# A change to a kernel

A Trainium2 kernel in raw Bass. Each change is traced through the code before it is run; then its result is given, and at the end why.

## The inputs

From the reference program:

~~~python
D_MODEL = 1024
BATCH = 1
SEQ = 512
DEPTH = 1
CHUNK = 64
BAND_PREV = 8
BAND = (BAND_PREV + 1) * CHUNK
REL_CLIP = 256
N_REL = REL_CLIP + CHUNK
W_A = D_MODEL // 2
HEAD_A = 64
H_A = W_A // HEAD_A
W_B = D_MODEL // 2
HEAD_B = 64
H_B = W_B // HEAD_B
DECAY_LORA = 64
A_LORA = 64
GATE_LORA = 128
D_FF = 4 * D_MODEL
ATT_COLS = 3 * W_A
RWKV_COLS = 3 * W_B + DECAY_LORA + A_LORA + GATE_LORA
GATE_COLS = 2 * D_MODEL
IN_COLS = ATT_COLS + RWKV_COLS + GATE_COLS
RMS_EPS = 1e-6
GN_EPS = HEAD_B * 1e-5
NEG_INF = -1e30
DEPTH_2 = 2
N_EVEN = (DEPTH_2 + 1) // 2
N_ODD = DEPTH_2 // 2
MIX_WIDTH = D_MODEL
HALF = MIX_WIDTH // 2
ML_HEADS = 4
ML_HD = HALF // ML_HEADS
ML_CHUNK = 64
FOX_HEADS = 8
FOX_HD = HALF // FOX_HEADS
FOX_QBLOCK = 128
SSM_HEADDIM = 64
SSM_HEADS = HALF // SSM_HEADDIM
SSM_GROUPS = 2
SSM_HPG = SSM_HEADS // SSM_GROUPS
SSM_STATE = 128
SSM_CONV = 4
SSM_CHUNK = 128
SSM_CONV_CH = HALF + 2 * SSM_GROUPS * SSM_STATE
POOL_WINDOWS = (2, 4, 8, 16)
FFN_CONV = 3
def setup_inputs(seed=0):
    out = dict(first_inputs(seed))
    for name, value in second_inputs(seed + 1).items():
        if name != "x":
            out[name + "_2"] = value
    return out
def setup_inputs(seed=0):
    import zlib
    import numpy as np
    out = dict(_drawn_inputs(seed))
    spreads = {}
    factors = {'ev_ml_norm_2': 8.0,
     'od_conv_b_2': 8.0,
     'od_d_skip_2': 8.0,
     'od_ssm_norm_2': 8.0,
     'od_pool_b_2': 8.0,
     'od_pool_scale_2': 2.824,
     'ffn_conv_b_2': 6.562}
    for name, (base, spread) in spreads.items():
        noise = np.random.default_rng([zlib.crc32(name.encode()), seed]).standard_normal(out[name].shape)
        drawn = base * np.exp(spread * noise) if base else spread * noise
        out[name] = __import__('jax').numpy.asarray(drawn.astype(out[name].dtype))
    for name, factor in factors.items():
        out[name] = (out[name] * factor).astype(out[name].dtype)
    return out
~~~

## The kernel

This version passes the check below. Parts that the changes do not touch are left out, as marked.

~~~python
from contextlib import ExitStack
import numpy as np
import concourse.bass as bass
from concourse import mybir
F32 = mybir.dt.float32
F32R = mybir.dt.float32r
BF16 = mybir.dt.bfloat16
I32 = mybir.dt.int32
ALU = mybir.AluOpType
ACT = mybir.ActivationFunctionType
AX_X = mybir.AxisListType.X
P = 128
T = 512
NT = T // P
# ... lines 15 to 19 left out
HD = 64
ML_HEADS = 4
# ... lines 22 to 33 left out
RWKV_ORDER = (12, 13, 4, 5, 6, 7, 0, 1, 2, 3, 8, 9, 10, 11)
EARLY_GATES = tuple((m, j) for m in range(3, 8) for j in range(2))
# ... lines 36 to 69 left out
    at, out = 0, {}
# ... lines 71 to 74 left out
class Signal:
    def __init__(self, sem):
        self.sem, self.base = sem, 0
    def at(self, n):
        return self.base + n
    def close(self, n):
        self.base += n
class Chain:
    def __init__(self, sem):
        self.sem, self.n = sem, 0
# ... lines 85 to 96 left out
        self.block, self.loaded, self.highs, self.lows, self.used = 0, 0, 0, 0, 0
# ... lines 98 to 105 left out
    def free(self, ins, signal=None, n=0):
# ... lines 107 to 115 left out
    def load(self, sp, upto=None):
# ... lines 117 to 159 left out
    def close(self):
        for signal, n in self.counts:
            signal.close(n)
def network(nc, x_t, vectors, constants, rel_rev, stream, bias_line, bias_rows, gate_rows, out_t):
    n_units = stream.shape[0]
    ctx = ExitStack()
    with ctx:
        def sb(name, shape, dt=F32):
            return ctx.enter_context(nc.sbuf_tensor(name, shape, dt))
        def sem(name):
            return ctx.enter_context(nc.semaphore(name))
# ... lines 171 to 195 left out
        col = sb("col", [P, 128])
# ... lines 197 to 201 left out
        ps = ctx.enter_context(nc.psum_tensor("ps", [P, 8, T], F32))
# ... lines 203 to 205 left out
        def c(name, i=0, n=None, rows=P):
            a, m = con_cols[name]
            return con[0:rows, a + i:a + i + (m if n is None else n)]
        ident = c("ident")
        eps_of = {RMS_EPS: c("eps", 0, 1), LN_EPS: c("eps", 1, 1), GN_EPS: c("eps", 2, 1)}
        one = ones[:, 0:1]
# ... lines 212 to 222 left out
        tile_ready = Signal(sem("tile_ready"))
        tile_read = Signal(sem("tile_read"))
        read_act = Signal(sem("tile_read_act"))
        act_out = Signal(sem("act_out"))
        act_out2 = Signal(sem("act_out2"))
        dve_out = Signal(sem("dve_out"))
        dve_out2 = Signal(sem("dve_out2"))
        dve_out3 = Signal(sem("dve_out3"))
        high_out = Signal(sem("high_out"))
# ... lines 232 to 243 stand in the diff
        norm_dve = Signal(sem("norm_dve"))
        norm_pool = Signal(sem("norm_pool"))
        norm_high = Signal(sem("norm_high"))
        norm_low = Signal(sem("norm_low"))
        norm_low2 = Signal(sem("norm_low2"))
        keys_turned, keys_kept, falls_out = Signal(sem("keys_turned")), Signal(sem("keys_kept")), Signal(sem("falls_out"))
        states_out, first_out, offset_out = Signal(sem("states_out")), Signal(sem("first_out")), Signal(sem("offset_out"))
        side_pe, side_act, side_dve = Signal(sem("side_pe")), Signal(sem("side_act")), Signal(sem("side_dve"))
        V, S, TE, G = nc.vector, nc.scalar, nc.tensor, nc.gpsimd
        def bank(b, a=0, n=T, rows=slice(0, P)):
            return ps[rows, b, a:a + n]
# ... lines 255 to 306 left out
        def product(pe, n_tiles, n_k, rhs, read, before=None, beside=None, prior=None, late=None):
# ... lines 308 to 400 left out
        def in_pairs(dve, first, second, alone=None, n=KD):
# ... lines 402 to 608 left out
        def row_parts(tile, j):
            return w[0:PARTS, tile, 256 * j:256 * (j + 1)].bitcast(BF16)
        def split_rows(dve, rows, n, tile, j, rest, rounded, done=None):
            left, part = w[0:n, rest, :], w[0:n, rounded, 0:256].bitcast(BF16)
            src = rows
            for k in range(3):
                dve_chain.link(dve, V.tensor_copy(part, src))
                ins = V.tensor_copy(row_parts(tile, j)[32 * k:32 * k + n], part)
                if k == 2 and done is not None:
                    ins.then_inc(done.sem, 1)
                    continue
                if k < 2:
                    ins = V.tensor_tensor(left, src, part, ALU.subtract)
                dve_chain.link(dve, ins)
                src = left
        def one_hot(hd, n):
            return one_head[0:PARTS, hd:hd + 1].to_broadcast([PARTS, n])
# ... lines 626 to 803 left out
        def stage_band():
# ... lines 805 to 809 left out
            sums, negs = col[:, 64:96], col[:, 96:128]
# ... lines 811 to 994 left out
            side_pe.close(NT)
            side_dve.close(NT)
        R, K, VV, CW, CG = 0, 8, 12, 16, 17
        AA, KK, GG, EE, AT, BO = 26, 30, 34, 38, 42, 46
        LW, CM = (18, 19, 22, 23), (20, 21, 24, 25)
        def stage_rwkv_in():
            raw = w[:, EE:EE + 3, :].rearrange("p a t -> p (a t)")
            pads = [raw[:, 0:T + 1], raw[:, T + 8:2 * T + 9]]
            u0 = wts.block // UNIT
            norms = col[:, 64:96]
# ... lines 1005 to 1011 stand in the diff
            def beside_pe(pe, n):
                t = n - 3
                if 0 <= t < 4:
# ... lines 1015 to 1017 left out
                    pe.wait_ge(side_act.sem, side_act.at(ACT_LOW))
                    if t:
                        pe.wait_ge(act_out2.sem, act_out2.at(t))
                    for b, lhs, rhs in ((4, v("w2a2", t * P, P)[0:HD], w[0:HD, CW, :]),
                                        (5, v("w2a2", t * P, P)[HD:P], w[HD:P, CW, :]),
                                        (6, v("g2", t * P, P), w[:, CG, :])):
                        TE.matmul(bank(b), lhs, rhs, start=True, stop=True).then_inc(side_pe.sem, 1)
                elif n == 9:
                    pe.wait_ge(norm_dve.sem, norm_dve.at(1))
                    for t in range(4):
                        for i in range(NT):
                            for h in range(2):
                                at = 8 * t + 2 * i + h
# ... lines 1031 to 1042 stand in the diff
                act_chain.link(act, S.activation(w[0:HD, CW, :], w[0:HD, CW, :], ACT.Tanh))
                S.activation(w[:, CG, :], w[:, CG, :], ACT.Sigmoid).then_inc(side_act.sem, 1)
            def keys(act, t):
# ... lines 1046 to 1048 left out
            def rates_act(act, t):
                for j, (out, f, bias) in enumerate(((LW[t], ACT.Sigmoid, v("w0", t)),
                                                    (AA + t, ACT.Sigmoid, v("a0", t)),
                                                    (GG + t, ACT.Copy, 0.0))):
                    act.wait_ge(side_pe.sem, side_pe.at(3 * t + j + 1))
# ... lines 1054 to 1088 left out
            def decays(dve, t):
# ... lines 1090 to 1096 left out
                V.tensor_tensor(chunks, chunks, middles(t).unsqueeze(2).to_broadcast([P, NT, P]),
                                ALU.subtract).then_inc(side_dve.sem, 1)
            def bonus(dve, t):
                V.scalar_tensor_tensor(w[:, BO + t, :], w[:, R + t, :], v("r_k", t), w[:, K + t, :], ALU.mult,
                                       ALU.mult).then_inc(dve_out3.sem, 1)
            def decayed(dve, t):
                dve.wait_ge(side_act.sem, side_act.at(ACT_EXP + t))
                dve.wait_ge(dve_out3.sem, dve_out3.at(t + 1))
                V.tensor_tensor(w[:, K + t, :], w[:, K + t, :], w[:, LW[t], :], ALU.mult)
                return V.tensor_tensor(w[:, R + t, :], w[:, R + t, :], w[:, CM[t], :], ALU.mult)
            def directions(dve, t):
                kk, at = w[:, KK + t, :], w[:, AT + t, :]
                dve.wait_ge(side_act.sem, side_act.at(ACT_EXP + t))
                dve.wait_ge(dve_out2.sem, dve_out2.at(t + 2))
# ... lines 1111 to 1119 stand in the diff
                    dve_chain.link(dve, V.tensor_scalar(norms, norms, 1e-12, None, ALU.max))
                    V.reciprocal(norms, norms).then_inc(norm_dve.sem, 1)
# ... lines 1122 to 1126 left out
                if 6 <= n < 10:
                    bonus(dve, n - 6)
                if n in (8, 9):
                    decayed(dve, n - 8)
                if n == 10:
                    dve.wait_ge(side_pe.sem, side_pe.at(PE_SPREAD))
                    for t in range(4):
                        kk = w[:, KK + t, :]
                        V.tensor_tensor(kk, kk, bank(4 + t), ALU.mult).then_inc(dve_out2.sem, 1)
                    directions(dve, 0)
                    decayed(dve, 2)
                elif n == 11:
                    directions(dve, 1).then_inc(ready_out.sem, 1)
                    directions(dve, 2)
# ... lines 1141 to 1151 stand in the diff
                product(pe, 14, KD, of(xs), dve_out, beside=beside_pe)
            weight_programs(block, act=False)
            @block.scalar
            def _(act):
                act.wait_ge(dve_out2.sem, dve_out2.at(1))
# ... lines 1157 to 1166 left out
            def _(dve):
# ... lines 1168 to 1172 left out
                V.memset(pads[1][:, 0:1], 0.0).then_inc(dve_out2.sem, 1)
                dve.wait_ge(dve_out2.sem, dve_out2.at(1))
# ... lines 1175 to 1184 left out
            dve_out2.close(5)
            dve_out3.close(4)
# ... lines 1187 to 1193 stand in the diff
        UT, UF, XX, BK = (EE, EE + 3), (EE + 1, AA + 3), (EE + 2, AA + 2), (AA, AA + 1)
        VTOK = CG
        ZS = CW
        LAST = LEVELS - 1
        def stage_rwkv_chunks():
            z = w[:, ZS, :]
            pe_s = (pe_out, pe_out2)
            dve_s = (dve_out, dve_out2)
            act_s = (act_out, act_out2)
            PE_TURN, PE_JOIN, PE_CROSS, PE_G, PE_SA, PE_YZ = 4, 20, 21, 22, 23, 24
            DVE_U, DVE_M, DVE_JOIN, DVE_CROSS, DVE_Z = 1, 2, 13, 14, 15
            ACT_TOK, ACT_T, ACT_UD, ACT_G, ACT_SA, ACT_I, ACT_Y = 1, 2, 8, 9, 10, 11, 12
# ... lines 1206 to 1219 left out
            def wait_dve(eng, g, ch, n):
                wait(eng, dve_s, g, ch, n, DVE_Z)
            def wait_act(eng, g, ch, n):
                wait(eng, act_s, g, ch, n, ACT_Y)
# ... lines 1224 to 1227 left out
            def uu(g, i, rows):
                return w[rows, UT[g], 256 + i * HD:256 + (i + 1) * HD]
# ... lines 1230 to 1238 left out
                return z[:, 2 * g * HD:2 * (g + 1) * HD].rearrange("p (a d) -> p a d", d=HD)
            def uf(g, r, a):
# ... lines 1241 to 1247 stand in the diff
            u0 = wts.block // UNIT
            GATE_BANK = 3
# ... lines 1250 to 1260 left out
            def _(pe):
# ... lines 1262 to 1275 left out
                def token_major(g, ch):
                    if ch:
# ... lines 1278 to 1284 stand in the diff
                                               w[:, src + 2 * g + a, cols(ch)], ident)
                    ins.then_inc(pe_s[g].sem, 1)
                def pairs(first):
                    def step(g, ch):
                        if first == 2:
                            wait_act(pe, g, ch, ACT_TOK)
                        elif ch:
                            wait_act(pe, g, ch - 1, ACT_Y)
                            wait_dve(pe, g, ch - 1, DVE_Z)
                        for j, (left, right) in enumerate(((KK, AT), (KK, R), (K, AT), (K, R))):
                            for i in (first, first + 1):
# ... lines 1296 to 1299 left out
                    return step
                def turned_block(g, i, r):
# ... lines 1302 to 1309 stand in the diff
                def t_block(l, g, i, r):
                    o = home(g, r)
                    return TE.matmul(ps[r, 4 * g + 2, i * HD:(i + 1) * HD], uu(g, i, o), xx(g, i, o), start=False,
                                     stop=(l == LAST - 1), skip_group_check=True)
                def u_block(g, i, o):
                    return TE.matmul(ps[o, 4 * g, i * HD:(i + 1) * HD], xx(g, i, o), uu(g, i, o), start=True,
                                     stop=True)
# ... lines 1317 to 1328 stand in the diff
                        wait_dve(pe, g, ch, DVE_M)
                def level_x(l, g, ch):
                    ready_x(l, g, ch)
                    for i in range(4):
                        for r in (UPPER, LOWER):
                            ins = x_block(g, i, r)
                    ins.then_inc(pe_s[g].sem, 1)
                def level_t(l, g, ch):
                    wait_dve(pe, g, ch, dve_level(l, "x"))
                    for i in range(4):
                        for r in (UPPER, LOWER):
# ... lines 1340 to 1378 left out
                def right_state(g, ch):
                    wait_dve(pe, g, ch, dve_level(LAST - 1, "u"))
                    for i in range(4):
                        t, r, zt = state_of(g, i)
                        TE.matmul(right_out(g, i), w[r, AT + t, cols(ch)], twice(zt), start=(i < 2), stop=False,
                                  skip_group_check=True)
                def right_values(g):
                    for i in range(4):
                        ins = TE.matmul(right_out(g, i), n4(g, i, 2), twice(values_of(g, i)), start=False, stop=True,
                                        skip_group_check=True)
# ... lines 1389 to 1398 left out
                def output_state(g, ch):
                    wait_dve(pe, g, ch, DVE_JOIN)
                    for i in range(4):
                        t, r, zt = state_of(g, i)
                        TE.matmul(output_at(g, i), zt, w[r, R + t, cols(ch)], start=(i < 2), stop=False,
                                  skip_group_check=True)
                def output(g, ch):
                    wait_act(pe, g, ch, ACT_SA)
                    taken = [w[:, XX[g], 256 + i * HD:256 + (i + 1) * HD] for i in range(4)]
                    for i in range(4):
                        TE.matmul(output_at(g, i), taken[i], n4(g, i, 1), start=False, stop=False,
                                  skip_group_check=True)
                    for i in range(4):
                        TE.matmul(output_at(g, i), values_of(g, i), n4(g, i, 3), start=False, stop=True,
                                  skip_group_check=True)
# ... lines 1414 to 1421 left out
                for ch in range(NT):
                    if ch == 0:
                        pe.wait_ge(ready_out.sem, ready_out.at(1))
# ... lines 1425 to 1431 left out
                    for g in range(2):
                        pairs(2)(g, ch)
# ... lines 1434 to 1439 stand in the diff
                    for l in range(1, LAST):
                        level_t_x(l, 0, l, ch)
                        level_u(l, 0, ch)
                        if l < LAST - 1:
                            level_t_x(l, 1, l + 1, ch)
# ... lines 1445 to 1462 left out
            def _(dve):
                def masked(first):
                    def step(g, ch):
                        wait_pe(dve, g, ch, pe_pair(g, ch, first))
# ... lines 1467 to 1472 left out
                def unit_blocks(first):
                    def step(g, ch):
                        wait_pe(dve, g, ch, pe_pair(g, ch, first))
# ... lines 1476 to 1486 left out
                def decay_state(g, ch):
                    at = 16 + 8 * g + ch
                    before = col[:, at:at + 5:4].unsqueeze(2).to_broadcast([P, 2, HD])
# ... lines 1490 to 1496 left out
                def add_u(l):
                    def step(g, ch):
                        wait_pe(dve, g, ch, pe_level(l, "u"))
# ... lines 1500 to 1505 stand in the diff
                    V.tensor_copy(w[o, XX[g], 0:256], ps[o, 4 * g + 1, 0:256]).then_inc(dve_s[g].sem, 1)
                def cross(g, ch):
                    wait_pe(dve, g, ch, PE_CROSS)
                    V.tensor_copy(uf(g, UPPER, HD), four(ps[UPPER, 4 * g + 2, 0:256])).then_inc(dve_s[g].sem, 1)
                def next_state(g, ch):
                    zt = state(g)
                    at = 32 + 8 * g + ch
                    after = col[:, at:at + 5:4].unsqueeze(2).to_broadcast([P, 2, HD])
# ... lines 1514 to 1517 left out
                for g in range(2):
                    dve_chain.link(dve, V.tensor_copy(four(w[:, UT[g], UNITY]), wide(c("ident64"))))
                for ch in range(NT):
                    if ch == 0:
                        dve.wait_ge(zero_out.sem, zero_out.at(1))
                    unit_blocks(0)(0, ch)
# ... lines 1524 to 1530 stand in the diff
                    masked(2)(0, ch)
                    masked(2)(1, ch)
                    for l in range(1, LAST):
                        mask_x(l)(0, ch)
# ... lines 1535 to 1540 stand in the diff
                                wait_dve(dve, g, ch - 1, DVE_Z)
                            decay_state(g, ch)
                        add_u(l)(0, ch)
# ... lines 1544 to 1550 left out
            def _(act):
                def zero(ap):
                    n = ap.shape[-1]
                    return S.activation(ap, ones[:, 0:n], ACT.Copy, scale=0.0)
                def token_major(g, ch):
                    wait_pe(act, g, ch, pe_token(g, ch))
                    S.activation(w[:, BK[g], :], bank(4 * g), ACT.Copy)
                    S.activation(w[:, VTOK, g * 256:(g + 1) * 256], bank(4 * g + 1, 0, 256),
# ... lines 1559 to 1567 stand in the diff
                def diagonal(g, ch):
                    wait_dve(act, g, ch, dve_level(LAST - 1, "u"))
                    for r in (UPPER, LOWER):
                        ins = S.activation(uf(g, r, r.start), four(w[home(g, r), UT[g], UNITY]), ACT.Copy)
                    ins.then_inc(act_s[g].sem, 1)
                def right_side(g, ch):
# ... lines 1574 to 1578 left out
                    ins.then_inc(act_s[g].sem, 1)
                def taken_up(g, ch):
                    wait_pe(act, g, ch, PE_SA)
                    S.activation(w[:, XX[g], 256:512], bank(4 * g + 2, 0, 256), ACT.Copy).then_inc(act_s[g].sem, 1)
                def unity(g, ch):
                    S.activation(four(w[:, UT[g], UNITY]), wide(c("ident64")), ACT.Copy).then_inc(act_s[g].sem, 1)
                def output(g, ch):
                    wait_pe(act, g, ch, PE_YZ)
                    S.activation(w[:, YB + 2 * g:YB + 2 * g + 2, cols(ch)],
                                 bank(4 * g + 1, 0, 256).rearrange("p (a t) -> p a t", a=2),
                                 ACT.Copy).then_inc(act_s[g].sem, 1)
                def stage_half(ch):
                    if ch == 2:
                        act.wait_ge(norm_pool.sem, norm_pool.at(1))
                    elif ch == 3:
                        act.wait_ge(*row_done(FIRST_ROW))
                    act.wait_ge(tile_ready.sem, tile_ready.at(ch + 1))
                    S.activation(staged[:, STAGED_IN[ch], :], bank(GATE_BANK), ACT.Copy).then_inc(read_act.sem, 1)
                act.wait_ge(ready_out.sem, ready_out.at(1))
                zero(z[:, 0:256])
# ... lines 1599 to 1608 stand in the diff
                    if ch == 0:
                        for g in range(2):
                            zero(w[:, UF[g], :])
# ... lines 1612 to 1623 left out
            def _(pool):
                def sum_halves(j):
# ... lines 1626 to 1637 stand in the diff
                                 ).then_inc(row_done(FIRST_ROW + j)[0], 16)
# ... lines 1639 to 1646 stand in the diff
                act_s[g].close(ACT_Y * NT)
        def stage_merge():
            GA, MG = 24, 28
            SQS = 38
            norms = col[:, 64:96]
            by_head = c("same_head")[:, 0::HD]
# ... lines 1653 to 1760 left out
            def _(dve):
# ... lines 1762 to 1774 left out
                normed, bonus = [], []
# ... lines 1776 to 1814 left out
        def stage_linear(n_k, src, mode, out=None, sums=None, before=None, prior=tile_read, scaled=False,
                         ready=split_ready):
# ... lines 1817 to 1924 left out
        def stage_relu2_up(before=None, prior=None):
# ... lines 1926 to 1998 left out
        ROWS = 28
        ML_PARTS, FORGET_PARTS = ROWS + 4, ROWS + 5
# ... lines 2001 to 2004 left out
        def stage_even_in():
# ... lines 2006 to 2028 left out
            def gates_act(act, m):
                if m == 5:
                    for j, n in ((1, 4), (2, 8)):
# ... lines 2032 to 2034 left out
                        S.activation(tmp, tmp, ACT.Ln, bias=ones[0:n, 0:1]).then_inc(side_act.sem, 1)
            def gates_dve(dve, m):
                if m == 2:
                    dve.wait_ge(side_pe.sem, side_pe.at(1))
                    V.tensor_scalar(scaled_bias, v("ev_b", 16, 4), EVEN_SCALE[4], None, ALU.mult)
                    V.tensor_copy(w[:, GATES, :], bank(4)).then_inc(side_dve.sem, 1)
                elif m == 4:
                    dve.wait_ge(side_pe.sem, side_pe.at(2))
# ... lines 2043 to 2047 left out
                elif m in (5, 6):
                    j, n = m - 4, (4, 8)[m - 5]
                    z, tmp, out = row(j, n), row(j + 3, n), row(j + 5, n)
                    dve.wait_ge(side_act.sem, side_act.at(j))
                    dve_chain.link(dve, V.tensor_scalar(out, z, 0.0, None, ALU.min))
                    dve_chain.link(dve, V.tensor_tensor(out, out, tmp, ALU.subtract))
                    dve_chain.link(dve, V.tensor_tensor_scan(z, ones[0:n, :], out, 0.0, ALU.mult, ALU.add))
                if m == 6:
                    V.tensor_tensor(row(0, 4), row(0, 4), row(1, 4), ALU.subtract).then_inc(side_dve.sem, 1)
# ... lines 2057 to 2066 stand in the diff
                    dve.wait_ge(side_pe.sem, side_pe.at(3))
                    V.tensor_copy(col[:, 16:32], bank(7, 0, 16)).then_inc(ready_out.sem, 1)
                    dve.wait_ge(ready_out.sem, ready_out.at(2))
# ... lines 2070 to 2119 left out
        def stage_even_mix():
# ... lines 2121 to 2127 left out
            sums, negs, lows = (col[:, a:a + 32] for a in (64, 96, 48))
# ... lines 2129 to 2137 left out
            def ml_steps(n):
                first = pair_steps(n_pairs - 1)
# ... lines 2140 to 2158 left out
            def each(cols):
                return cols.unsqueeze(2).to_broadcast([P, ML_HEADS, P])
            def ml_cols(tile, i):
                return tile[:, i * ML_HEADS:(i + 1) * ML_HEADS]
            PAIRED = 2 * n_pairs
# ... lines 2164 to 2172 stand in the diff
                    if p == 0:
                        pe.wait_ge(read_act.sem, read_act.at(0))
                        pe.wait_ge(ready_out.sem, ready_out.at(-1))
# ... lines 2176 to 2180 left out
                    for hh in range(2):
                        decays(SCORE + hh, 2 * t + hh, i, width(p), FORGET_PARTS, False).then_inc(score_out.sem, 1)
# ... lines 2183 to 2306 left out
            def _(dve):
                def pair_peak(p):
                    for hh in range(2):
                        at = 2 * p + hh
                        dve.wait_ge(score_out.sem, score_out.at(at + 1))
                        mx = col[:, hh:hh + 1]
                        dve_chain.link(dve, V.reduce_max(mx, bank(SCORE + hh, 0, width(p)), AX_X))
                        V.tensor_scalar(negs[:, at:at + 1], mx, -1.0, None, ALU.mult).then_inc(dve_out.sem, 1)
                def reciprocals(i):
                    s = sums[:, HEADS * i:HEADS * (i + 1)]
                    dve.wait_ge(act_out.sem, act_out.at(HEADS * (i + 1)))
                    V.reciprocal(s, s).then_inc(dve_out3.sem, 1)
                def pair_store(i):
                    dve.wait_ge(pe_out2.sem, pe_out2.at(KH * (i + 1)))
                    dve.wait_ge(side_pe.sem, side_pe.at(i + 1))
# ... lines 2322 to 2325 left out
                def peak(n):
                    i, hd = item(n)
# ... lines 2328 to 2335 stand in the diff
                    dve.wait_ge(pe_out3.sem, pe_out3.at(n + 1))
                    V.tensor_tensor_reduce(a, bank(PRODUCT, 0, width(n)), a, 1.0, 0.0, ALU.mult, ALU.add,
                                           sums[:, n:n + 1]).then_inc(dve_out2.sem, 1)
                def centre(i):
                    s, total = ml_cols(sums, i), col[:, 4:4 + ML_HEADS]
                    vals = by_head(value_bank(i))
                    done = (i + 1) * ML_HEADS
                    dve.wait_ge(dve_out2.sem, dve_out2.at(done))
                    dve_chain.link(dve, V.scalar_tensor_tensor(s, s, -1.0, s, ALU.mult, ALU.max))
                    dve.wait_ge(side_act.sem, side_act.at(2 * i + 1))
# ... lines 2346 to 2348 left out
                    if i >= 2:
                        dve.wait_ge(side_pe.sem, side_pe.at(NT + i - 1))
# ... lines 2351 to 2353 left out
                def normalise(i):
                    s, r = ml_cols(sums, i), col[:, 12:12 + ML_HEADS]
                    out = by_head(divided[i % 2])
                    dve.wait_ge(side_act.sem, side_act.at(2 * i + 2))
                    dve_chain.link(dve, V.reciprocal(r, r))
                    dve_chain.link(dve, V.tensor_tensor(r, r, s, ALU.mult))
                    V.tensor_tensor(out, out, each(r), ALU.mult).then_inc(dve_out3.sem, 1)
                def store(i):
                    dve.wait_ge(side_pe.sem, side_pe.at(NT + i + 1))
# ... lines 2363 to 2367 left out
                def mlstm_lows(i):
                    dve.wait_ge(norm_high.sem, norm_high.at(NT + i + 1))
                    dve.wait_ge(norm_low2.sem, norm_low2.at(NT))
                    V.tensor_tensor(mlstm_low[:, :, own(i)], w[:, HM:HM + KH, own(i)],
                                    mlstm_high[:, :, own(i)].bitcast(F32), ALU.subtract).then_inc(norm_low.sem, 1)
# ... lines 2373 to 2395 left out
                for n in range(n_ml):
                    if n + 1 < n_ml:
                        peak(n + 1)
# ... lines 2399 to 2404 stand in the diff
                        normalise(i - 1)
                    if i >= 2 and hd == 0:
# ... lines 2407 to 2417 left out
            def _(act):
                def pair_exps(p):
                    if p >= 2:
                        act.wait_ge(pe_out.sem, pe_out.at(2 * p - 2))
                    for hh in range(2):
                        at = 2 * p + hh
                        act.wait_ge(dve_out.sem, dve_out.at(at + 1))
                        S.activation(forget_e[p % 2][hh][:, 0:width(p)], bank(SCORE + hh, 0, width(p)), ACT.Exp,
                                     bias=negs[:, at:at + 1], accum_out=sums[:, at:at + 1]).then_inc(act_out.sem, 1)
                def pair_copy(p):
                    if p >= 2:
                        act.wait_ge(pe_out2.sem, pe_out2.at(p - 1))
                    for hh in range(2):
                        act.wait_ge(pe_out.sem, pe_out.at(2 * p + hh + 1))
                        S.activation(forget_pt[p % 2][hh][:, 0:width(p)], bank(TURN + hh, 0, width(p)),
                                     ACT.Copy).then_inc(act_out2.sem, 1)
                def exps(n):
                    act.wait_ge(dve_out.sem, dve_out.at(PAIRED + n + 1))
                    if n >= 2:
                        act.wait_ge(pe_out.sem, pe_out.at(PAIRED + n - 1))
                    S.activation(e[n % 2][:, 0:width(n)], bank(SCORE + n % 2, 0, width(n)), ACT.Exp,
                                 bias=negs[:, n:n + 1]).then_inc(act_out.sem, 1)
                def copy(n):
                    act.wait_ge(pe_out.sem, pe_out.at(PAIRED + n + 1))
                    if n >= 2:
                        act.wait_ge(pe_out2.sem, pe_out2.at(n_pairs + n - 1))
# ... lines 2444 to 2450 stand in the diff
                        at = i * ML_HEADS + hd
                        ins = S.activation(w[:, SQUARES, own(hd)], divided[i % 2][:, own(hd)], ACT.Square,
                                           scale=sums[:, at:at + 1], accum_out=col[:, 8 + hd:9 + hd])
                    ins.then_inc(var_out.sem, 1)
                def root(i):
                    act.wait_ge(var_out.sem, var_out.at(i + 1))
                    S.activation(col[:, 12:12 + ML_HEADS], col[:, 8:8 + ML_HEADS], ACT.Sqrt, scale=1.0 / P,
                                 bias=eps_of[LN_EPS]).then_inc(side_act.sem, 1)
                def highs(n, src, dst):
                    act.wait_ge(side_dve.sem, side_dve.at(n + 1))
                    i = n % NT
                    S.activation(dst[:, :, own(i)], w[:, src:src + KH, own(i)], ACT.Copy).then_inc(norm_high.sem, 1)
# ... lines 2463 to 2505 left out
            def _(pool):
                def forget_lows(i):
                    pool.wait_ge(norm_high.sem, norm_high.at(i + 1))
                    pool.wait_ge(tile_read.sem, tile_read.at(TURNS_DONE))
                    G.tensor_tensor(forget_low[:, :, own(i)], w[:, HF2:HF2 + KH, own(i)],
                                    forget_high[:, :, own(i)].bitcast(F32), ALU.subtract).then_inc(norm_low2.sem, 1)
# ... lines 2512 to 2521 left out
            pe_out.close(PAIRED + n_ml)
            pe_out2.close(n_pairs + n_ml)
            pe_out3.close(n_ml)
            dve_out.close(PAIRED + n_ml)
            dve_out2.close(n_ml)
            dve_out3.close(2 * NT)
            act_out.close(PAIRED + n_ml)
            act_out2.close(PAIRED + n_ml)
            var_out.close(NT)
            centre_out.close(2 * NT)
# ... lines 2532 to 2537 stand in the diff
            norm_low2.close(NT)
        def stage_conv_ffn_up(layer):
# ... lines 2540 to 2550 left out
            def _(act):
                def gate(j):
# ... lines 2553 to 2556 left out
                    S.activation(hidden2[:, 0, j, :], w[:, y0 + 2 * j % 4, :], ACT.Copy).then_inc(high_out.sem, 1)
# ... lines 2558 to 3089 left out
def weight_stream(a):
# ... lines 3091 to 3094 left out
    parts = [head[:12].reshape(-1, P, P)] + [gates[j, m] for m, j in EARLY_GATES] + [head[[12 + m for m in RWKV_ORDER]].reshape(-1, P, P)]
# ... lines 3096 to 3118 left out
        at, k = cols[name]
# ... lines 3120 to 3156 left out
    row, colm = i[:, None], i[None, :]
    def put(name, m):
        at, k = cols[name]
# ... lines 3160 to 3176 left out
def kernel(**inputs):
# ... lines 3178 to 3191 left out
    rows = nc.dram_tensor("bias_rows", (HEADS, P * (DIAG_PAD + 1)), F32, kind="Internal").ap()
    gates = nc.dram_tensor("gate_rows", (len(GATE_ROWS), P, T), F32, kind="Internal").ap()
# ... lines 3194 to 3197 left out
~~~

## The check

Each version is built for the chip and then run in the instruction-level simulator with its race detector on. The run must end, and the outputs must be finite and agree with the reference within bounds. A version can fail by a data race, a semaphore race, a deadlock, NaN or inf, wrong values, a read of memory that it has not written, or a refusal by the build. The simulator fills memory that was never written with NaN and refuses most reads of bytes that still belong to an earlier tile. The race detector takes semaphore waits and drains, with what follows from them, as order. Queue order serves between TensorE's matmuls and transposes, except in the row-tile case below; on another engine it does not order a compute instruction's write after an earlier compute instruction's read, whatever the distance. It also counts as data races, when nothing orders them, two engines on one PSUM bank and 32-partition quadrant, reads included; two matmuls from different row tiles of one tiling mode into one bank and quadrant; and two Pool instructions in which different Q7 cores both read or both write the same 16 partitions, the cores being counted from each operand's start partition. A wait on an engine's compute instruction covers its earlier compute instructions. Most reads of SBUF or PSUM bytes last written under another tensor's name are refused, padding included.

## Change 1, to the kernel above

~~~diff
--- before.py
+++ after.py
@@ -232,12 +232,14 @@
         low_out = Signal(sem("low_out"))
         var_out = Signal(sem("var_out"))
         centre_out = Signal(sem("centre_out"))
+        floor_out = Signal(sem("floor_out"))
         pe_out = Signal(sem("pe_out"))
         pe_out2 = Signal(sem("pe_out2"))
         pe_out3 = Signal(sem("pe_out3"))
         score_out = Signal(sem("score_out"))
         ready_out = Signal(sem("ready_out"))
         zero_out = Signal(sem("zero_out"))
+        zero_out2 = Signal(sem("zero_out2"))
         dma_out = Signal(sem("dma_out"))
         norm_pe = Signal(sem("norm_pe"))
         norm_act = Signal(sem("norm_act"))
@@ -1005,7 +1007,7 @@
             one_less_mu, one_less_ka = col[:, 96:110], col[:, 110:114]
             by_head = c("same_head")[:, 0::HD]
             RATE = float(np.exp(-0.5))
-            PE_LOW, PE_SPREAD, PE_BONUS = 12, 13, 14
+            PE_LOW, PE_SPREAD = 12, 13
             ACT_LOW, ACT_ROOT, ACT_EXP = 1, 2, 3
             def middles(t):
                 return col[:, 16 + 4 * t:20 + 4 * t]
@@ -1031,12 +1033,6 @@
                                 ins = TE.matmul(bank(4 + t, i * P, P, half(h)),
                                                 norms[:, at:at + 1].to_broadcast([P, HD]), ident, start=True,
                                                 stop=True)
-                    ins.then_inc(side_pe.sem, 1)
-                elif n == 11:
-                    pe.wait_ge(dve_out3.sem, dve_out3.at(4))
-                    pe.wait_ge(dve_out2.sem, dve_out2.at(5))
-                    for t in range(4):
-                        ins = TE.matmul(bank(4 + t), c("same_head"), w[:, BO + t, :], start=True, stop=True)
                     ins.then_inc(side_pe.sem, 1)
             def low_rank(act):
                 act.wait_ge(dve_out.sem, dve_out.at(2))
@@ -1111,9 +1107,6 @@
                 V.scalar_tensor_tensor(at, kk, -1.0, at, ALU.mult, ALU.mult)
                 dve_chain.link(dve, V.tensor_tensor(kk, kk, w[:, AA + t, :], ALU.mult))
                 return V.tensor_tensor(kk, kk, w[:, LW[t], :], ALU.mult)
-            def add_bonus(dve, t):
-                dve.wait_ge(side_pe.sem, side_pe.at(PE_BONUS))
-                return V.tensor_tensor(w[:, BO + t, :], bank(4 + t), w[:, VV + t, :], ALU.mult)
             def beside_dve(dve, n):
                 if n == 7:
                     dve.wait_ge(side_act.sem, side_act.at(ACT_ROOT))
@@ -1141,11 +1134,6 @@
                 elif n == 12:
                     decayed(dve, 3)
                     directions(dve, 3).then_inc(ready_out.sem, 1)
-                    for t in range(2):
-                        add_bonus(dve, t)
-                elif n == 13:
-                    add_bonus(dve, 2)
-                    add_bonus(dve, 3).then_inc(ready_out.sem, 1)
             @block.tensor
             def _(pe):
                 pe.wait_ge(tile_read.sem, tile_read.at(0))
@@ -1187,7 +1175,7 @@
             norm_dve.close(1)
             act_out.close(4)
             act_out2.close(4)
-            side_pe.close(PE_BONUS)
+            side_pe.close(PE_SPREAD)
             side_act.close(ACT_EXP + 3)
             side_dve.close(4)
         N4 = (LW[0], LW[2])
@@ -1241,7 +1229,7 @@
                 return w[r, UF[g], :].rearrange("p (a t) -> p a t", a=4)[:, :, a:a + HD]
             UPPER, LOWER = half(0), half(1)
             UNITY = slice(256, 512)
-            MOVED_BANK = 7
+            MOVED_AT, BONUS_BANK = 256, 7
             JOIN_OUT = (LOWER, UPPER)
             def home(g, r):
                 return r if g == 0 else (LOWER if r == UPPER else UPPER)
@@ -1278,7 +1266,7 @@
                         wait_act(pe, g, ch - 1, ACT_Y)
                     for j, src in enumerate((KK, K, VV)):
                         if ch == 0 and j == 2 * (1 - g):
-                            pe.wait_ge(ready_out.sem, ready_out.at(2 + g))
+                            pe.wait_ge(ready_out.sem, ready_out.at(2))
                             pe.wait_ge(dve_out.sem, dve_out.at(0))
                         for a in range(2):
                             ins = TE.transpose(bank(4 * g + j // 2, (j % 2) * 256 + a * P, P),
@@ -1302,8 +1290,9 @@
                     return TE.matmul(ps[r, 4 * g + 2, i * HD:(i + 1) * HD], uu(g, i, r), c("ident64")[r, :],
                                      start=(i == 0), stop=False, skip_group_check=True)
                 def moved_block(i, r):
-                    TE.matmul(ps[home(1, r), MOVED_BANK, i * HD:(i + 1) * HD], c("ident64")[r, :], uu(1, i, r),
-                              start=True, stop=True)
+                    return TE.matmul(ps[home(1, r), 6, MOVED_AT + i * HD:MOVED_AT + (i + 1) * HD],
+                                     c("ident64")[r, :], uu(1, i, r), start=False, stop=True,
+                                     skip_group_check=True)
                 def x_block(g, i, r):
                     return TE.matmul(ps[home(g, r), 4 * g + 1, i * HD:(i + 1) * HD], n4(g, i, 0, r, r.start, HD),
                                      tt(g, i, r), start=True, stop=True)
@@ -1317,12 +1306,17 @@
                 def turn(g, ch):
                     wait_dve(pe, g, ch, DVE_U)
                     for i in range(4):
+                        for r in (UPPER, LOWER):
+                            ins = turned_block(g, i, r)
                         if g == 1:
                             for r in (UPPER, LOWER):
-                                moved_block(i, r)
-                        for r in (UPPER, LOWER):
-                            ins = turned_block(g, i, r)
+                                ins = moved_block(i, r)
                     ins.then_inc(pe_s[g].sem, 1)
+                def bonus(ch):
+                    if ch == 0:
+                        pe.wait_ge(dve_out3.sem, dve_out3.at(0))
+                    TE.matmul(bank(BONUS_BANK), c("same_head"), w[:, BO + ch, :], start=True, stop=True
+                              ).then_inc(side_pe.sem, 1)
                 def ready_x(l, g, ch):
                     wait_act(pe, g, ch, ACT_T if l == 1 else act_level(l - 1))
                     if l == 1:
@@ -1434,6 +1428,8 @@
                     dense = half_gate(ch)
                     for g in range(2):
                         turn(g, ch)
+                        if g:
+                            bonus(ch)
                         for _ in range(AFTER_TURNS[g]):
                             next(dense)
                     level_x(1, 0, ch)
@@ -1500,6 +1496,9 @@
                         V.tensor_tensor(w[:, UT[g], UNITY], w[:, UT[g], UNITY], bank(4 * g, 0, 256),
                                         ALU.add).then_inc(dve_s[g].sem, 1)
                     return step
+                def add_bonus(ch):
+                    dve.wait_ge(side_pe.sem, side_pe.at(ch + 1))
+                    V.tensor_tensor(w[:, BO + ch, :], bank(BONUS_BANK), w[:, VV + ch, :], ALU.mult)
                 def join(g, ch):
                     wait_pe(dve, g, ch, PE_JOIN)
                     o = JOIN_OUT[g]
@@ -1524,7 +1523,7 @@
                     masked(0)(0, ch)
                     unit_blocks(2)(0, ch)
                     if ch == 0:
-                        dve.wait_ge(zero_out.sem, zero_out.at(2))
+                        dve.wait_ge(zero_out2.sem, zero_out2.at(1))
                     masked(0)(1, ch)
                     unit_blocks(0)(1, ch)
                     unit_blocks(2)(1, ch)
@@ -1535,6 +1534,8 @@
                         if l > 1:
                             add_u(l - 1)(1, ch)
                         mask_x(l)(1, ch)
+                        if l == 2:
+                            add_bonus(ch)
                         if l > LAST - 3:
                             g = l - (LAST - 2)
                             if ch:
@@ -1559,9 +1560,8 @@
                                  ACT.Copy).then_inc(act_s[g].sem, 1)
                 def inverse(g, ch):
                     wait_pe(act, g, ch, PE_TURN)
-                    if g == 1:
-                        S.activation(w[:, UT[g], UNITY], bank(MOVED_BANK, 0, 256), ACT.Copy)
-                    S.activation(w[:, UT[g], 0:256], bank(4 * g + 2, 0, 256), ACT.Copy).then_inc(act_s[g].sem, 1)
+                    n = 512 if g else 256
+                    S.activation(w[:, UT[g], 0:n], bank(4 * g + 2, 0, n), ACT.Copy).then_inc(act_s[g].sem, 1)
                 def level_t(l, g, ch):
                     wait_pe(act, g, ch, pe_level(l, "t"))
                     S.activation(w[:, UT[g], 0:256], bank(4 * g + 2, 0, 256), ACT.Copy).then_inc(act_s[g].sem, 1)
@@ -1599,10 +1599,6 @@
                 for i in range(4):
                     ins = zero(w[:, N4[0] + i, :])
                 ins.then_inc(zero_out.sem, 1)
-                act.wait_ge(ready_out.sem, ready_out.at(2))
-                for i in range(4):
-                    ins = zero(w[:, N4[1] + i, :])
-                ins.then_inc(zero_out.sem, 1)
                 for ch in range(NT):
                     token_major(0, ch)
                     token_major(1, ch)
@@ -1626,12 +1622,17 @@
                     pool.wait_ge(read_act.sem, read_act.at(2 * j + 2))
                     G.tensor_tensor(staged[:, j, :], staged[:, 0, :], staged[:, 1, :], ALU.add
                                     ).then_inc(norm_pool.sem, 1)
+                pool.wait_ge(ready_out.sem, ready_out.at(2))
+                for i in range(4):
+                    ins = G.memset(w[:, N4[1] + i, :], 0.0)
+                ins.then_inc(zero_out2.sem, 1)
                 for j in range(2):
                     wts.subtract_low(pool, G, u0 + j + SPLIT)
                     sum_halves(j)
             @block.sync
             def _(sp):
                 for j in range(2):
+                    wait_dve(sp, 1, j, DVE_JOIN)
                     wts.load(sp, u0 + j + SPLIT + RING)
                     sp.wait_ge(norm_pool.sem, norm_pool.at(j + 1))
                     sp.dma_start(gate_rows[FIRST_ROW + j], staged[:, j, :]
@@ -1639,8 +1640,10 @@
             tile_ready.close(NT)
             read_act.close(NT)
             norm_pool.close(2)
-            zero_out.close(2)
-            ready_out.close(3)
+            zero_out.close(1)
+            ready_out.close(2)
+            side_pe.close(NT)
+            zero_out2.close(1)
             for g in range(2):
                 pe_s[g].close(PE_YZ * NT)
                 dve_s[g].close(DVE_Z * NT)
@@ -2057,10 +2060,9 @@
                     dve_chain.link(dve, V.tensor_scalar(row(3), row(2), -1.0, None, ALU.mult))
                     dve_chain.link(dve, V.memset(w[:, ML_PARTS:ML_PARTS + 2, :], 0.0))
                     dve.wait_ge(side_dve.sem, side_dve.at(4))
-                elif m in (7, 9, 12, 13):
-                    n, first, tile, j = {7: (8, ROWS + 2, FORGET_PARTS, 0), 9: (8, ROWS + 3, FORGET_PARTS, 1),
-                                         12: (4, ROWS + 1, ML_PARTS, 0), 13: (4, ROWS, ML_PARTS, 1)}[m]
-                    split_rows(dve, w[0:n, first, :], n, tile, j, ROWS + 6, ROWS + 7, ready_out if m == 9 else None)
+                elif m in (9, 13):
+                    n, first, tile = {9: (8, ROWS + 3, FORGET_PARTS), 13: (4, ROWS, ML_PARTS)}[m]
+                    split_rows(dve, w[0:n, first, :], n, tile, 1, ROWS + 6, ROWS + 7, ready_out if m == 9 else None)
                     if m == 9:
                         dve.wait_ge(ready_out.sem, ready_out.at(1))
                 elif m == 14:
@@ -2164,9 +2166,7 @@
             @block.tensor
             def _(pe):
                 def decays(b, hd, i, wd, parts, start):
-                    d = bank(b, 0, wd)
-                    TE.matmul(d, row_parts(parts, 0)[:, i * P:(i + 1) * P], one_hot(hd, wd), start=start, stop=False)
-                    TE.matmul(d, one_hot(hd, P), row_parts(parts, 1)[:, 0:wd], start=False, stop=False)
+                    TE.matmul(bank(b, 0, wd), one_hot(hd, P), row_parts(parts, 1)[:, 0:wd], start=start, stop=False)
                     return TE.matmul(bank(b, i * P, P), ident_h[:, :], diag_qk_h[:, :], start=False, stop=True)
                 def pair_scores(p):
                     i, t = pair(p)
@@ -2328,8 +2328,11 @@
                     dve.wait_ge(score_out.sem, score_out.at(PAIRED + n + 1))
                     mx = bank(SCORE + n % 2, T - 1, 1) if width(n) < T else col[:, n % 2:n % 2 + 1]
                     dve_chain.link(dve, V.reduce_max(mx, bank(SCORE + n % 2, 0, width(n)), AX_X))
-                    V.tensor_scalar(negs[:, n:n + 1], mx, col[:, 16 + 4 * i + hd:17 + 4 * i + hd], -1.0, ALU.max,
-                                    ALU.mult).then_inc(dve_out.sem, 1)
+                    V.tensor_scalar(negs[:, n:n + 1], mx, 0.0, -1.0, ALU.max, ALU.mult).then_inc(dve_out.sem, 1)
+                def floor_exponents(i):
+                    dve.wait_ge(dve_out.sem, dve_out.at(PAIRED + (i + 1) * ML_HEADS))
+                    V.tensor_tensor(ml_cols(lows, i), ml_cols(negs, i), ml_cols(col[:, 16:32], i),
+                                    ALU.subtract).then_inc(floor_out.sem, 1)
                 def weight(n):
                     a = e[n % 2][:, 0:width(n)]
                     dve.wait_ge(act_out.sem, act_out.at(PAIRED + n + 1))
@@ -2399,6 +2402,8 @@
                     weight(n)
                     evict(jobs_at(ml_steps(n - 1) if n else pair_steps(n_pairs - 1)), jobs_at(ml_steps(n)))
                     i, hd = item(n)
+                    if hd == ML_HEADS - 1:
+                        floor_exponents(i)
                     if i and hd == 1:
                         centre(i - 1)
                     if i and hd == 3:
@@ -2444,7 +2449,8 @@
                     S.activation(pt[n % 2][:, 0:width(n)], bank(TURN + 1, 0, width(n)),
                                  ACT.Copy).then_inc(act_out2.sem, 1)
                 def floor(i):
-                    S.activation(ml_cols(lows, i), ml_cols(negs, i), ACT.Exp).then_inc(side_act.sem, 1)
+                    act.wait_ge(floor_out.sem, floor_out.at(i + 1))
+                    S.activation(ml_cols(lows, i), ml_cols(lows, i), ACT.Exp).then_inc(side_act.sem, 1)
                 def squares(i):
                     act.wait_ge(centre_out.sem, centre_out.at(2 * i + 2))
                     for hd in range(ML_HEADS):
@@ -2532,6 +2538,7 @@
             side_pe.close(2 * NT)
             side_dve.close(2 * NT)
             side_act.close(2 * NT)
+            floor_out.close(NT)
             norm_act.close(KH)
             norm_high.close(2 * NT)
             norm_low.close(NT)
~~~

### Trace

1. The hunks in order.
- New semaphores `floor_out`, `zero_out2`.
- `PE_BONUS` dropped. The `n == 11` matmuls go with their waits `dve_out3.at(4)` and `dve_out2.at(5)`. `add_bonus` goes with the third `ready_out` increment; `side_pe` closes at 13.
- `MOVED_AT, BONUS_BANK = 256, 7`. Both groups of `token_major` gate on `ready_out.at(2)`.
- `moved_block` writes bank 6, columns 256 to 511, `start=False`, after `turned_block`.
- New TensorE `bonus(ch)` into bank 7; new DVE `add_bonus(ch)` at `l == 2`.
- DVE gates on `zero_out2.at(1)`; `inverse` copies 512 columns for g = 1.
- Zeroing of `N4[1]` moves from ScalarE to Pool; SP gates on `DVE_JOIN`; closes adjusted.
- `split_rows` for j = 0 dropped; `decays` loses its first matmul.
- `peak` clamps at 0; `floor_exponents` writes `lows`; `floor` reads `lows`; `floor_out.close(NT)`.

2. Counts. `ready_out` is now raised twice in `stage_rwkv_in`, after `directions(dve, 1)` and `directions(dve, 3)`, and closes at 2. `zero_out` has 1 increment, `zero_out2` 1, and `side_pe` in the chunk stage 4 = NT. `side_pe.at(1)` is 14 past the earlier base, so only `bonus(0)` meets it. `dve_out3.at(0)` after `close(4)` covers the four DVE writes of `BO + t`. Every count agrees with its close.

3. Removed waits. `dve_out2.at(5)` kept banks 4 to 7 from TensorE until the DVE read them at n == 10. The first chunk-stage writes for both groups stand behind `ready_out.at(2)`: for g = 1 at j = 0 (banks 4, 5), for g = 0 at j = 2, and banks 6, 7 come later in the TensorE queue. That increment is on a DVE instruction issued after the n == 10 reads, and a wait covers earlier ones. The old `ready_out.at(3)` also covered n == 13 work; `dve_out.at(0)` stays and covers the 14 tile reads. In `RWKV_ORDER` the VV tiles come last, and `bonus(0)` follows that wait, so `add_bonus` reads finished VV.

4. Row tiles in bank 6. Old order: `moved_block` in bank 7, `turned_block` in bank 6. For g = 1, `turned_block(1, i, UPPER)` has operands on partitions 0 to 63 and writes `ps[UPPER, 6, ...]`; LOWER has operands on 64 to 127 and writes `ps[LOWER, 6, ...]`. Each quadrant saw a single row tile.
New order, i = 0:
- turned UPPER: row tile 0, bank 6, quadrants 0 and 1, columns 0 to 63.
- turned LOWER: row tile 64, bank 6, quadrants 2 and 3.
- moved UPPER: operands `c("ident64")[UPPER]` and `uu(1, 0, UPPER)`, row tile 0. The output is `ps[home(1, UPPER), 6, 256:320]`, and `home` gives LOWER, quadrants 2 and 3.
- moved LOWER: row tile 64, output UPPER, quadrants 0 and 1.

All four are 64 by 64, one tiling mode. Turned LOWER (row tile 64) and moved UPPER (row tile 0) are neighbours in the queue and write bank 6, quadrants 2 and 3. Is anything between them? The loop has no wait; the only increment is `ins.then_inc(pe_s[g].sem, 1)` after i = 3, and the only wait, `wait_dve(pe, g, ch, DVE_U)`, comes before all sixteen matmuls. Queue order does not serve across row tiles. Disjoint columns do not help: the Trainium skill, "PSUM — Partial Sum Buffer", states that two TensorE writes from different row tiles of one tiling mode into one bank and quadrant collide, and that the guard goes by bank and quadrant, not by address. `skip_group_check=True` names the accumulation group, not an order.

Did the passing code hold such a pair? In bank 7, UPPER rows wrote only LOWER quadrants and LOWER rows only UPPER. `t_block` for g = 1 uses rows `home(g, r)` into `ps[r, 6]`, the opposite row tile to `turned_block`, but it stands behind `wait_dve(... "x")`, which follows `PE_TURN` through ScalarE and `x_block`. The new pair has no such wait: an unordered pair at ch = 0, g = 1, i = 0, on every schedule.

5. Written-bits in bank 6. `turned_block` with `start=(i == 0)` clears the bank on both halves; `moved_block` with `start=False` finds columns 256 to 511 clear and overwrites. Columns 0 to 255 keep their bits for `t_block`. `inverse` copies 0 to 511 into `w[:, UT[1], 0:512]`, the two old copies joined, all columns written. The values would be right.

6. Bank 7 and `BO`. `bonus(ch)` writes bank 7; `add_bonus(ch)` reads it after `side_pe.at(ch + 1)`. For ch = 1, `bonus(1)` follows `pairs`' `wait_dve(pe, g, 0, DVE_Z)`, a DVE instruction issued after `add_bonus(0)` at l == 2, so the read is covered; likewise for ch = 2, 3. `add_bonus(3)` is covered by the last `next_state` increments. Whether `right_out`, `output_at` or the pair outputs use bank 7 lies in lines left out.

7. Pool memset. `N4[1] + i` are tiles 22 to 25, that is `LW[2]`, `LW[3]`, `CM[2]`, `CM[3]`. Their last DVE readers, `decayed(dve, 3)` and `directions(dve, 3)`, are covered by `ready_out.at(2)`, and ScalarE's writes by the `side_act` waits inside those. The four memsets start at partition 0 on different tiles, so each core keeps its own partitions. SBUF targets are legal for Pool. `masked(0)(1, 0)` stands behind `zero_out2.at(1)`.

8. SP wait. `wait_dve(sp, 1, 0, DVE_JOIN)` delays the load for j = 0 until chunk 0's join. A cycle through the load needs work ahead of that join to wait for it; `half_gate` and `load` are left out, so this is not settled from the printed lines.

9. `decays`. The dropped matmul added one constant per query row. For the forgetting softmax, `pair_peak` subtracts the row maximum, so the constant cancels. With `start=False` the remaining matmul accumulates on the scores; with `start=True` it opens the group. `row_parts(parts, 0)` has no printed reader now.

10. mLSTM stabiliser. Old: D = F + R, m = max(max D, c), floor exp(−m). New: negs = −max(max R, 0), floor exp(negs − c). If c = F, old m = F + max(max R, 0), the weights exp(R − max(max R, 0)) match, and the floor exp(−F − m') matches. What fills `col[:, 16:32]` through bank 7 is left out; the algebra agrees under c = F.

11. `floor_exponents(i)`. At n = 3, `dve_out.at(PAIRED + 4)` is raised by `peak(3)`, issued at n = 2; at n = 15, `peak(15)` at n = 14 gives PAIRED + 16. No self-block. `lows` is `col[:, 48:80]`; `ml_cols(lows, i)` spans columns 48 to 63, short of `sums` at 64. `floor(i)` reads after `floor_out.at(i + 1)`, four increments, closed at NT. The placing of `floor(i)` in the ScalarE queue is left out; its DVE producer needs only `exps` up to n = 4i + 3.

12. Weighing. Certain on every schedule: step 4, turned LOWER against moved UPPER in bank 6, quadrants 2 and 3, different row tiles with no semaphore between, met in the first chunk of `stage_rwkv_chunks`. Possible only and resting on unseen lines: another user of bank 7 (step 6), a cycle through the SP wait (step 8), a value mismatch in the later stage (step 10). The forecast is a data race reported as a PSUM bank conflict at `turn(1, 0)`.

Verdict before the run: it fails with a data race (chance of passing: 10 in 100).

### Result

The version failed with a data race.

~~~text
PsumBankConflict: PSUM bank conflict (core 0): PE WRITE(ps) and the earlier PE WRITE(ps) both use PSUM bank 6, partitions 64-95, and nothing orders them: the earlier instruction is PE instruction #1240 and engine PE is only synchronized with PE instructions through #1222. PSUM collision: two Tensor Engine matmuls from different row tiles (stationary operands at SBUF partitions 64 and 0, tiling mode 64x64) write the same PSUM bank quadrant (partitions 64-127 and 64-127) without ordering. The PE array runs different row tiles of one tiling mode concurrently; on trn2 this is NRT error 1004 (PSUM_COLLISION) at 4 or more fp32 columns per matmul and silently wrong sums at 1-2 columns.
Prior Instruction I-2682 :  PE Matmult out=[dt.float32@ps_set+265216:[[4096, 64], [1, 64]]] in=[dt.float32@con_set+99136:[[1539, 64], [1, 64]], dt.float32@work_set+1659648:[[25600, 64], [1, 64]]] start_tensor_calc=True stop_tensor_calc=False tile_size=(64, 64) tile_position=(64, 64) 
Current Instruction I-2683 :  PE Matmult out=[dt.float32@ps_set+265472:[[4096, 64], [1, 64]]] in=[dt.float32@work_set+21248:[[25600, 64], [1, 64]], dt.float32@con_set+640:[[1539, 64], [1, 64]]] start_tensor_calc=False stop_tensor_calc=True tile_size=(64, 64) tile_position=(0, 64) 
~~~

## Trying a fix

Step 4 of the trace found this fault: prior I-2682, at `tile_position=(64, 64)`, is turned LOWER and current I-2683, at `(0, 64)`, is moved UPPER, both in bank 6, partitions 64-127. The repair must supply one TensorE wait between all `turned_block` and all `moved_block` matmuls.

~~~diff
--- before.py
+++ after.py
@@ -241,4 +241,5 @@
         zero_out = Signal(sem("zero_out"))
         zero_out2 = Signal(sem("zero_out2"))
+        turned_out = Signal(sem("turned_out"))
         dma_out = Signal(sem("dma_out"))
         norm_pe = Signal(sem("norm_pe"))
@@ -1309,5 +1310,8 @@
                         for r in (UPPER, LOWER):
                             ins = turned_block(g, i, r)
-                        if g == 1:
+                    if g == 1:
+                        ins.then_inc(turned_out.sem, 1)
+                        pe.wait_ge(turned_out.sem, turned_out.at(ch + 1))
+                        for i in range(4):
                             for r in (UPPER, LOWER):
                                 ins = moved_block(i, r)
@@ -1645,4 +1649,5 @@
             side_pe.close(NT)
             zero_out2.close(1)
+            turned_out.close(NT)
             for g in range(2):
                 pe_s[g].close(PE_YZ * NT)
~~~

The wait covers all eight turned matmuls before the first moved one, and the moved ones of the two row tiles write opposite halves. Both halves of bank 6 are cleared first, so the moved columns overwrite. `turned_out` rises once per chunk and closes at `NT`; its increment precedes its own wait, so it cannot block. Faults hidden until now, in bank 7, the SP wait or the later stabiliser, remain the main risk. Chance of passing: 77 in 100.

The patched version passed the check.

The run confirms that one wait per chunk, between the eight `turned_block` and the eight `moved_block` matmuls, removes the conflict and that the values agree; the patched version was not run on a chip. It is a cure: the order is real, and bank 6, the 512-column copy in `inverse` and the rest of the change stay. It gives up the interleaving of turned and moved matmuls for g = 1 and takes one more semaphore. The "must" in the try is too strict: a separate bank for the moved blocks, as in the passing kernel, would also remove the pair. The other hunks passed only together.

## Why change 1 failed

The deciding rule is in the message and agrees with the Trainium skill, "PSUM — Partial Sum Buffer": different row tiles of one tiling mode may not write one bank and quadrant unordered, whatever the columns. In the passing kernel `moved_block` wrote bank 7, so within `turn` each quadrant of each bank saw one row tile.

A chip would be harmed: that page reports error 1004 at 4 or more fp32 columns per matmul, and these write 64 (not run on a chip).

The trace in hindsight. Step 4 decided it. One sentence of step 3 is too wide: for g = 0 the wait on `ready_out.at(2)` stands only at j = 2, so in `token_major(0, 0)` the transposes at j = 0 and 1 write bank 0 ahead of it, and the first writes of that group do not stand behind it; for banks 4 to 7, which the removed wait guarded, nothing changes. The last clause of step 11 is too narrow: for i of 1 or more, `centre(i - 1)` stands ahead of `floor_exponents(i)` in the DVE queue and waits for `side_act.at(2 * i - 1)`, so the producer also needs earlier ScalarE work than `exps`; the run showed no deadlock from it. Steps 6, 8, 10 and 11 rested on left-out lines, step 10 on the guess c = F. The patched version keeps `bonus` in bank 7 at its place, the SP wait, the shortened `decays`, the new stabiliser and `floor_exponents`, so the simulator run clears those doubts. It also keeps the bank 6 layout and the joined copy of step 5, and its values passed. The trace named no second certain fault, and none showed.

To carry over. When a change packs the outputs of 64-row matmuls into a PSUM bank already in use, list for each bank and quadrant the start partition of every writer's operands; two different row tiles of one tiling mode need an order between them, such as a semaphore wait, or separate banks or quadrants, even at disjoint columns.
